# A change to a kernel

A Trainium2 kernel in raw Bass. Each change is traced through the code before it is run; then its result is given, and at the end why.

## The inputs

From the reference program:

~~~python
D_MODEL = 2048
BATCH = 1
SEQ = 256
DEPTH = 2
DEC_BATCH = 1
DEC_SEQ = 64
PAST_LEN = 128
CHUNK = 64
N_META = 16
ROPE_THETA = 10000.0
EPS = 1e-6
Q_BLOCK = 128
N_AB = (DEPTH + 1) // 2
N_CD = DEPTH // 2
A_HEADS = 8
A_KV_HEADS = 2
A_HEAD_DIM = D_MODEL // 2 // A_HEADS
IDX_HEADS = 16
IDX_DIM = 64
TOPK_MAX = 256
B_HEADS = 8
B_Q_RANK = D_MODEL // 4
B_KV_RANK = D_MODEL // 8
B_NOPE = 128
B_ROPE = 64
B_V = D_MODEL // 2 // B_HEADS
C_WIDTH = D_MODEL // 2
C_BLOCKS = 8
C_BLOCK = C_WIDTH // C_BLOCKS
CONV_W = 4
RG_C = 8.0
D_HEADS = 4
D_KDIM = D_MODEL // 2 // D_HEADS
D_VDIM = 256
D_FF = 4 * D_MODEL
AB_SPLITS = [A_HEADS * A_HEAD_DIM, A_KV_HEADS * A_HEAD_DIM, A_KV_HEADS * A_HEAD_DIM,
             IDX_HEADS * IDX_DIM, IDX_DIM, IDX_HEADS, B_Q_RANK, B_KV_RANK, B_ROPE]
AB_IN = sum(AB_SPLITS)
AB_OUT = A_HEADS * A_HEAD_DIM + B_HEADS * B_V
CD_SPLITS = [C_WIDTH, C_WIDTH, D_HEADS * D_KDIM, D_HEADS * D_KDIM, D_HEADS * D_VDIM, D_HEADS * D_VDIM]
~~~

The reference program's inputs, by name, type and shape:

~~~text
x_prompt: float32 [1, 256, 2048]
x_sample: float32 [1, 64, 2048]
cache_a_k: float32 [1, 1, 128, 2, 128]
cache_a_v: float32 [1, 1, 128, 2, 128]
cache_a_kidx: float32 [1, 1, 128, 64]
cache_b_latent: float32 [1, 1, 128, 256]
cache_b_krope: float32 [1, 1, 128, 64]
state_c_conv: float32 [1, 1, 3, 1024]
state_c_h: float32 [1, 1, 1024]
state_d_s: float32 [1, 1, 4, 256, 256]
meta_tokens: float32 [16, 2048]
norm_mix: float32 [2, 2048]
norm_mlp: float32 [2, 2048]
ab_w_in: float32 [1, 2048, 3472]
ab_w_out: float32 [1, 2048, 2048]
a_q_norm: float32 [1, 128]
a_k_norm: float32 [1, 128]
b_q_lat_norm: float32 [1, 512]
b_w_uq: float32 [1, 512, 1536]
b_kv_lat_norm: float32 [1, 256]
b_w_ukv: float32 [1, 256, 2048]
b_qn_norm: float32 [1, 128]
b_qr_norm: float32 [1, 64]
b_kn_norm: float32 [1, 128]
b_kr_norm: float32 [1, 64]
cd_w_in: float32 [1, 2048, 6144]
cd_w_out: float32 [1, 2048, 2048]
c_conv_w: float32 [1, 4, 1024]
c_conv_b: float32 [1, 1024]
c_gate_a_w: float32 [1, 8, 128, 128]
c_gate_a_b: float32 [1, 1024]
c_gate_x_w: float32 [1, 8, 128, 128]
c_gate_x_b: float32 [1, 1024]
c_lambda: float32 [1, 1024]
d_out_norm: float32 [1, 256]
mlp_w_up: float32 [2, 2048, 8192]
mlp_w_down: float32 [2, 8192, 2048]
~~~

## The kernel

This version passes the check below. Parts that the changes do not touch are left out, as marked.

~~~python
from contextlib import ExitStack
import numpy as np
import concourse.bass as bass
from concourse import mybir
F32 = mybir.dt.float32
F32R = mybir.dt.float32r
ACT = mybir.ActivationFunctionType
ALU = mybir.AluOpType
P = 128
D = 2048
KT = D // P
NS_TOK, NMETA, SEQ = 64, 16, 256
TP = NMETA + SEQ
T = NS_TOK + TP
PAST = 128
KEYS = PAST + T
CHUNK = 64
EPS = 1e-6
# ... lines 19 to 22 left out
U_UQ = U_ABIN + CU * N_ABIN
U_KN = U_UQ + 6
# ... lines 25 to 39 left out
KA, KK, WI, QI, CKV, VA, CQ, QA = 0, 2, 3, 4, 12, 14, 16, 20
CX, CG, DK, DQ, DV, DG = 0, 8, 16, 24, 32, 40
# ... lines 42 to 44 left out
SEG = [0, 208, 416, 752]
# ... lines 46 to 48 left out
TOPK_S, TOPK_P = (PAST + NS_TOK) // 4, SEQ // 4
NEG, TAKEN = -1e30, -3e38
GAIN = {}
_n = 0
# ... lines 53 to 59 stand in the diff
GAMMA = [1.0 - 2.0 ** (-5.0 - h) for h in range(4)]
def at(i, per, c):
    if i is None:
        return c
    return i * per + c
class Chain:
    def __init__(self, eng, sem):
        self.eng, self.sem, self.n = eng, sem, 0
    def mark(self, ins):
        ins.then_inc(self.sem, 1)
        self.n += 1
        return self.n
    def need(self, n):
        self.eng.wait_ge(self.sem, n)
    def link(self, ins):
        self.need(self.mark(ins))
def build(nc, x_in, wstream, gains_in, cst_in, tabs_in, adm_in, ret_in, decq_in,
# ... lines 77 to 79 left out
    with ctx:
        def sem(name):
            return ctx.enter_context(nc.semaphore(name))
        base, end = 16512, 229344
        cur = [base]
        def keep(name, shape, dt=F32):
# ... lines 86 to 89 left out
        def place(name, shape, offset, dt=F32):
            size = int(np.prod(shape[1:])) * 4
            assert offset % 32 == 0 and offset + size <= end, (name, offset, size, end)
            return nc.alloc_sbuf_tensor_at(name, shape, dt, offset=offset)
        TB = T * 4
# ... lines 95 to 100 left out
        tab = keep("tab", [P, 4, T])
        rstd = keep("rstd", [P, T])
        gains = keep("gains", [P, NGAIN])
# ... lines 104 to 112 left out
        ident, swap, ones, pairs = (cst[:, i, :] for i in range(4))
        decq = place("decq", [P, 4, NS_TOK], tab_at + 2 * TB)
        A = cur[0]
        xh = place("xh", [P, KT, T], A, F32R)
# ... lines 117 to 126 stand in the diff
        kn = place("kn", [P, 8, KEYS], B + 12 * TB)
        C = B + 28 * TB
        kpad = place("kpad", [P, 4, KEYS], C)
        C2 = C + 4 * KEYS * 4
        adm = place("adm", [P, SEG[3]], C2)
# ... lines 132 to 141 stand in the diff
        rb4 = place("rb4", [P, 4, T], W + 3 * SEG[3] * 4)
        sqm = place("sqm", [P, 4, T], W + 3 * SEG[3] * 4)
        sdr = place("sdr", [P, T], W + 3 * SEG[3] * 4 + 4 * TB)
# ... lines 145 to 147 left out
        V = W + 9 * 1024 + 4096 + 3072
        kA = place("kA", [P, 2, KEYS], V)
        kk = place("kk", [P, KEYS], V + 2 * KEYS * 4)
        vA = place("vA", [P, 4, 256], V + 3 * KEYS * 4)
# ... lines 152 to 157 stand in the diff
        mt2 = place("mt2", [P, 4, T], B + 36 * TB)
        ssq = place("ssq", [P, 4, T], W)
        sst = place("sst", [P, 4, T], W + 4 * TB)
# ... lines 161 to 183 left out
        PS = ctx.enter_context(nc.psum_tensor("PS", [P, 8, 512], F32))
        def gcol(name, i=0, rows=slice(0, P)):
            c = GAIN[name] + i
            return gains[rows, c:c + 1]
        stage_full = [sem(f"stage_full{i}") for i in range(NR)]
        hi_ready = sem("hi_ready")
        lo_ready = sem("lo_ready")
        unit_done = sem("unit_done")
        evac = sem("evac")
        const_in = sem("const_in")
        x_in_s = sem("x_in_s")
        past_in = sem("past_in")
        pad_zero = sem("pad_zero")
        xh_ready, xl_ready = sem("xh_ready"), sem("xl_ready")
# ... lines 198 to 216 stand in the diff
        sc_psum, smax, p_ready, pn_ready = sem("sc_psum"), sem("smax"), sem("p_ready"), sem("pn_ready")
# ... lines 218 to 249 left out
        X_FINAL = [0, G_MLP0, G_CDIN, G_MLP1]
# ... lines 251 to 271 stand in the diff
            for s in range(NR):
                sp.dma_start(stage[:, s, :], wstream[s]).then_inc(stage_full[s], 16)
            with sp.Fori(1, N_UNITS // NR) as i:
                for s in range(NR):
                    sp.wait_ge(lo_ready, i * NR + (s + 1 - NR))
                    sp.dma_start(stage[:, s, :], wstream[i * NR + s]).then_inc(stage_full[s], 16)
            for u in range(N_UNITS // NR * NR, N_UNITS):
                sp.wait_ge(lo_ready, u - NR + 1)
                sp.dma_start(stage[:, u % NR, :], wstream[u]).then_inc(stage_full[u % NR], 16)
        @block.scalar
        def _(act):
            ch = Chain(act, achain)
            def split(u, i=None, per=0):
                s = u % NR
                act.wait_ge(stage_full[s], at(i, 16 * per // NR, 16 * (u // NR + 1)))
                if u >= NR:
                    act.wait_ge(unit_done, at(i, per, u - NR + 1))
                act.activation(w_hi[:, s, :], stage[:, s, :], ACT.Copy).then_inc(hi_ready, 1)
# ... lines 290 to 294 left out
            def norm_prep(n):
                if n == 0:
                    act.wait_ge(x_in_s, 16)
                    act.wait_ge(const_in, 48)
                else:
                    act.wait_ge(evac, X_FINAL[n])
                for t in range(KT):
                    act.activation(xh[:, t, :], x[:, t, :], ACT.Copy,
                                   scale=gcol("norm", 16 * n + t)).then_inc(xh_ready, 1)
            def rms(n):
                def f():
                    act.wait_ge(ssum_done, n + 1)
# ... lines 307 to 329 stand in the diff
                        g = g0 + s
# ... lines 331 to 336 left out
                    if 2 <= s < 10:
# ... lines 338 to 341 left out
                        act.activation(pta[:, g % 2], PS[:, 4, :].rearrange("p (a b) -> p a b", a=4),
                                       ACT.Copy).then_inc(pta_ready, 1)
# ... lines 344 to 380 left out
            act.dma_start(kk[:, 0:PAST], past_kk).then_inc(past_in, 16)
            act.dma_start(vA[:, 0, :], past_v).then_inc(past_in, 16)
            act.dma_start(lat[:, :, 0:PAST], past_lat).then_inc(past_in, 16)
# ... lines 384 to 389 left out
            act.activation(spt[:, 1, :], spt[:, 0, :], ACT.Exp, scale=-1.0).then_inc(sp_exp, 1)
            def ab_piece(g, j):
                if g == 1:
                    if j == 4:
# ... lines 394 to 404 stand in the diff
                    if (g, j) == (gc, k + 4):
                        for h in (2 * n, 2 * n + 1):
# ... lines 407 to 410 left out
                            act.activation(rt[:, h % 2, 0:416], PS[:, b, 0:416], ACT.Relu, scale=1.0 / 32)
                            act.activation(rt[:, h % 2, 416:752], PS[:, b + 1, 0:336], ACT.Relu,
# ... lines 413 to 419 stand in the diff
                    act.activation(sdm[:, 0, :], PS[:, 7, 0:T], ACT.Sqrt, scale=1.0 / 256,
                                   bias=gcol("eps")).then_inc(latsd, 1)
                    act.wait_ge(va_psum, 1)
                    act.activation(vA[:, 2:4, :], PS[:, 5, :].rearrange("p (a b) -> p a b", a=2), ACT.Copy)
                    act.activation(vA[0:80, 1, :], PS[0:80, 6, 0:256], ACT.Copy).then_inc(tok_copied, 1)
                if g == 5 and j == 4:
                    act.wait_ge(evac, 5)
                    act.activation(sqm[:], zt[:, CQ:CQ + 4, :], ACT.Square).then_inc(latsq, 1)
                if g == 5 and j == 6:
                    act.wait_ge(latms, 2)
                    act.activation(sdm[:, 1, :], PS[:, 0, 0:T], ACT.Sqrt, scale=1.0 / 512,
                                   bias=gcol("eps")).then_inc(latsd, 1)
                if (g, j) in ((6, 4), (7, 3)):
                    if g == 6:
# ... lines 434 to 439 stand in the diff
                                   bias=gcol("eps", rows=slice(0, 8))).then_inc(qa_sd, 1)
            for g in range(N_ABIN):
                for j in range(NR, CU + NR):
                    split(U_ABIN + CU * g + j)
                    if g == 0 and j == NR + 5:
# ... lines 445 to 454 stand in the diff
                if k % 2:
                    c = k // 2
# ... lines 457 to 481 stand in the diff
                    step(U_ABOUT + CU * c, i, 2 * CU)
# ... lines 483 to 487 left out
            def gate_piece(c, j):
                g = c - 2
                if 0 <= g < 4:
                    if j == 4:
                        act.wait_ge(evac, G_CDIN + 1 + g // 2)
# ... lines 493 to 584 left out
        def _(dve):
            ch = Chain(dve, dchain)
            def split(u, i=None, per=0):
                s = u % NR
                dve.wait_ge(hi_ready, at(i, per, u + 1))
                dve.tensor_tensor(w_lo[:, s, :], stage[:, s, :], w_hi[:, s, :].bitcast(F32),
                                  ALU.subtract).then_inc(lo_ready, 1)
# ... lines 592 to 594 left out
            def norm_prep(n):
                if n:
                    dve.wait_ge(evac, X_FINAL[n])
                for t in range(KT):
                    dve.wait_ge(xh_ready, 16 * n + t + 1)
                    dve.scalar_tensor_tensor(xl[:, t, :], x[:, t, :], gcol("norm", 16 * n + t),
                                             xh[:, t, :].bitcast(F32), ALU.mult,
                                             ALU.subtract).then_inc(xl_ready, 1)
# ... lines 603 to 609 left out
            def take_scaled(u0, g, dst, i=None, su=0, sg=0):
                dve.wait_ge(unit_done, at(i, su, u0 + CU))
                dve.tensor_tensor(dst, banks(g), rstd4, ALU.mult).then_inc(evac, 1)
            def take_added(u0, g, dst, i=None, su=0, sg=0):
                dve.wait_ge(unit_done, at(i, su, u0 + CU))
# ... lines 615 to 653 stand in the diff
                        g = g0 + s
# ... lines 655 to 657 left out
                        for q in range(3):
                            src = PS[:, 2 * (g % 2) + q // 2, SEG[q] - 416 * (q // 2):SEG[q + 1] - 416 * (q // 2)]
# ... lines 660 to 722 left out
            ch.link(dve.tensor_scalar(z_, lam, -1.0, 0.0, ALU.mult, ALU.max))
            ch.link(dve.scalar_tensor_tensor(u_, u_, 2.0, z_, ALU.mult, ALU.add))
            dve.tensor_scalar(sp8[:, 0, :], u_, 8.0, None, ALU.mult).then_inc(sp_ready, 1)
# ... lines 726 to 731 stand in the diff
                    kA_, kk_ = kA[:, :, PAST:], kk[:, PAST:]
# ... lines 733 to 753 stand in the diff
                        dve.tensor_tensor(kk_, kk_, sdm[:, 0, :], ALU.mult).then_inc(k_turned, 1)
                if g in (2, 3):
# ... lines 756 to 767 stand in the diff
                            dve.wait_ge(tok_copied, 1)
                            dve.wait_ge(past_in, 80)
# ... lines 770 to 794 left out
                if g == 5 and j >= 4:
# ... lines 796 to 798 left out
                    rows = [q for q in range(3) if r < (TOPK_S if q == 0 else TOPK_P) // 8]
# ... lines 800 to 806 left out
                if g == 6 and j == 4:
                    ch.link(dve.tensor_scalar(biasA[:], acc[:], TAKEN / 2, NEG, ALU.is_gt, ALU.mult))
                    dve.tensor_tensor(biasA[:], biasA[:], adm[:], ALU.add).then_inc(bias_ready, 1)
# ... lines 810 to 828 stand in the diff
                    ab_piece(g, j)
# ... lines 830 to 848 stand in the diff
                    step(U_ABOUT + CU * c, i, 2 * CU)
# ... lines 850 to 973 left out
        def _(pe):
            def product(u, j, kt, rh, rl, first, last, bank0, m=4, i=None, su=0, width=T):
                s = u % NR
                for o in range(m):
                    c = 512 * j + P * o
                    wh, wl = w_hi[:, s, c:c + P], w_lo[:, s, c:c + P]
                    out = PS[:, bank0 + o, 0:width]
                    pe.matmul(out, wh, rh, start=first, stop=False)
                    pe.matmul(out, wh, rl, start=False, stop=False)
                    mm = pe.matmul(out, wl, rh, start=False, stop=last)
                return mm
            def chunk(u0, g, xh, xl, i=None, su=0, sg=0, need=None, hook=None):
                if g >= 2 or i is not None:
                    pe.wait_ge(evac, at(i, sg, g - 1))
                for k in range(CU):
# ... lines 989 to 995 left out
                    mm.then_inc(unit_done, 1)
# ... lines 997 to 1000 left out
            def sum_squares(n):
                def f(k=5):
# ... lines 1003 to 1005 left out
                    if n:
                        pe.wait_ge(evac, NORM_G[n])
                    for j in range(4):
# ... lines 1009 to 1032 stand in the diff
                        g = g0 + s
                        if s >= 2:
# ... lines 1035 to 1052 left out
                    if s >= 3:
# ... lines 1054 to 1059 left out
                        for q, (t0, t1_) in enumerate(QN):
                            out = PS[:, 6 + g % 2, t0:t1_]
                            n = t1_ - t0
                            full = {0: [(0, 0)], 1: [(1, 2)], 2: [(2, 2), (3, 3)]}[q]
                            pe.matmul(out, values(h, 1)[0:80], ptb[0:80, g % 2, q, 0:n], start=True,
                                      stop=False)
                            for a, (slot, k) in enumerate(full):
                                mm = pe.matmul(out, values(h, k), pta[:, g % 2, slot, 0:n], start=False,
                                               stop=a == len(full) - 1)
                        mm.then_inc(o_psum, 1)
            pe.wait_ge(const_in, 48)
# ... lines 1071 to 1078 stand in the diff
                    if (g, k) == (1, 1):
# ... lines 1080 to 1104 stand in the diff
                            pe.wait_ge(qi_turned, 2)
                            pe.wait_ge(kpad_ready, 1)
                        if n == 3:
                            pe.wait_ge(evac, 4)
# ... lines 1109 to 1130 left out
                    if (g, k) == (5, 1):
                        pe.wait_ge(evac, 5)
# ... lines 1133 to 1136 left out
                    if (g, k) in ((6, 1), (7, 0)):
                        pe.wait_ge(evac, g)
                        pe.wait_ge(qa_sq, g - 5)
                        for j in range(4):
# ... lines 1141 to 1163 stand in the diff
                    pe.wait_ge(latsd, 1)
# ... lines 1165 to 1172 left out
            pe.wait_ge(latl_ready, 1)
            pe.wait_ge(qa_turned, 1)
            for c in range(3):
                if c:
                    pe.wait_ge(qkv_evac, c)
                for k in range(2):
                    u = U_UQ + 2 * c + k
                    pe.wait_ge(lo_ready, u + 1)
                    for j in range(2):
                        kt = 2 * k + j
                        mm = product(u, j, kt, qlath[:, kt, :], qlatl[:, kt, :], kt == 0, kt == 3, 4)
# ... lines 1184 to 1216 stand in the diff
                                 stop=True)
# ... lines 1218 to 1344 left out
        def _(pool):
# ... lines 1346 to 1362 left out
            def send(dst, src):
                pool.dma_start(dst, src).then_inc(out_s, 16)
# ... lines 1365 to 1370 stand in the diff
            for slot, (src, dst) in enumerate(((0, 0), (0, 32), (32, 0), (32, 32))):
# ... lines 1372 to 1374 left out
            e.then_inc(kpad_ready, 1)
            send(k_out, kA[:, :, PAST:])
            send(kk_out, kk[:, PAST:])
            pool.wait_ge(evac, 4)
            send(v_out, zt[:, VA:VA + 2, :])
            pool.wait_ge(lat_ready, 1)
# ... lines 1381 to 1490 left out
    kdec = np.zeros((P, 4, 3), np.float32)
# ... lines 1492 to 1508 left out
def kernel(**inputs):
    import concourse.bacc as _bacc
    from concourse.bass_utils import run_bass_kernel_spmd as _run
    np_ = np
    a = {k: np_.asarray(v) for k, v in inputs.items()}
    f4 = np_.float32
    tabs, cst, adm, ret, kdec, decq = constants()
# ... lines 1516 to 1564 left out
    mkr = np_.zeros((P, 1), f4)
# ... lines 1566 to 1571 stand in the diff
        + [a["a_q_norm"][0][:, None], a["a_k_norm"][0][:, None], kkg, pair_rows(a["b_qr_norm"][0]),
           a["b_qn_norm"][0][:, None], a["b_kn_norm"][0][:, None], cols(a["b_q_lat_norm"][0]),
# ... lines 1574 to 1580 stand in the diff
    past_v = a["cache_a_v"][0, 0].reshape(PAST, 256)
    past_lat = a["cache_b_latent"][0, 0].T.reshape(2, P, PAST).transpose(1, 0, 2)
# ... lines 1583 to 1595 left out
    for name, shape in outs:
# ... lines 1597 to 1602 left out
    y, k, v, lat = rows(o["y"]), rows(o["k"]), rows(o["v"]), rows(o["lat"])
    kk = o["kk"].T
# ... lines 1605 to 1614 left out
    return tuple(np_.ascontiguousarray(z) for z in res)
~~~

## The check

Each version is built for the chip and then run in the instruction-level simulator with its race detector on. The run must end, and the outputs must be finite and agree with the reference within bounds. A version can fail by a data race, a semaphore race, a deadlock, NaN or inf, wrong values, a read of memory that it has not written, or a refusal by the build. The simulator fills memory that was never written with NaN and refuses most reads of bytes that still belong to an earlier tile.

## Change 1, to the kernel above

~~~diff
--- before.py
+++ after.py
@@ -53,7 +53,7 @@
 for _name, _w in (("norm", 64), ("aq", 1), ("ak", 1), ("kk", 1), ("qr", 1), ("qn", 1), ("kn", 1),
                   ("qlat", 4), ("kvlat", 2), ("conv_w", 32), ("conv_b", 8), ("ga_b", 8), ("gx_b", 8),
                   ("lam", 8), ("dn", 2), ("h0", 8), ("eps", 1), ("mkr", 1), ("mki", 1), ("kdec", 12),
-                  ("sel128", 15), ("sel64", 15)):
+                  ("sel128", 15), ("sel64", 15), ("selpair", 14)):
     GAIN[_name] = _n
     _n += _w
 NGAIN = _n
@@ -117,10 +117,14 @@
         xl = place("xl", [P, KT, T], A + KT * TB, F32R)
         moh = place("moh", [P, KT, T], A, F32R)
         mol = place("mol", [P, KT, T], A + KT * TB, F32R)
-        qlath = place("qlath", [P, 4, T], A + 8 * TB, F32R)
-        lath = place("lath", [P, 2, KEYS], A + 12 * TB, F32R)
-        qlatl = place("qlatl", [P, 4, T], A + 24 * TB, F32R)
-        latl = place("latl", [P, 2, KEYS], A + 28 * TB, F32R)
+        qlath = place("qlath", [P, 4, T], A, F32R)
+        qlatl = place("qlatl", [P, 4, T], A + KT * TB, F32R)
+        lath = place("lath", [P, 2, KEYS], A + 8 * TB, F32R)
+        latl = place("latl", [P, 2, KEYS], A + 8 * TB + 2 * KEYS * 4, F32R)
+        sdq = place("sdq", [P, 2, T], A + 14 * TB)
+        sqq = place("sqq", [P, 12, T], A + 20 * TB)
+        rbq = place("rbq", [P, 4, T], A + 24 * TB)
+        sdk = place("sdk", [P, KEYS], A + 28 * TB)
         B = A + 2 * KT * TB
         zt = place("zt", [P, 28, T], B)
         qb = place("qb", [P, 12, T], B)
@@ -132,10 +136,7 @@
         C3 = C2 + SEG[3] * 4
         lat = place("lat", [P, 2, KEYS], C3)
         W = C3 + 2 * KEYS * 4
-        sqb = place("sqb", [P, 2, KEYS], W)
-        sdb = place("sdb", [P, 2, KEYS], W + 2 * KEYS * 4)
-        ra = place("ra", [P, 2, T], W + 4 * KEYS * 4)
-        rb = place("rb", [P, 2, T], W + 4 * KEYS * 4 + 2 * TB)
+        sqk = place("sqk", [P, 2, 4, KEYS], W)
         acc = place("acc", [P, SEG[3]], W)
         rt = place("rt", [P, 2, SEG[3]], W + SEG[3] * 4)
         sq4 = place("sq4", [P, 4, T], W + SEG[3] * 4)
@@ -152,6 +153,7 @@
         biasA = place("biasA", [P, SEG[3]], V + 3 * KEYS * 4 + 4096)
         sdm = place("sdm", [P, 2, T], V + 3 * KEYS * 4 + 4096 + SEG[3] * 4)
         vB = place("vB", [P, 4, 1024], V)
+        pairrow = place("pairrow", [P, 4, P], V + 16384)
         hh = place("hh", [P, 16, T], B, F32R)
         hl = place("hl", [P, 16, T], B + 16 * TB, F32R)
         mt1 = place("mt1", [P, 4, T], B + 32 * TB)
@@ -198,19 +200,20 @@
         ssq_ready, ssum_done, rms_ready = sem("ssq_ready"), sem("ssum_done"), sem("rms_ready")
         dchain, achain, pchain = sem("dchain"), sem("achain"), sem("pchain")
         hh_ready, hl_ready, hsq_done = sem("hh_ready"), sem("hl_ready"), sem("hsq_done")
-        sq_ready, msq_ready, sd_ready = sem("sq_ready"), sem("msq_ready"), sem("sd_ready")
-        ab_ready, rot_ready, turned = sem("ab_ready"), sem("rot_ready"), sem("turned")
         latsq, latms, latsd, lat_ready, lath_ready, latl_ready = (
             sem("latsq"), sem("latms"), sem("latsd"), sem("lat_ready"), sem("lath_ready"),
             sem("latl_ready"))
         va_psum, tok_copied = sem("va_psum"), sem("tok_copied")
-        k_sq, k_ab, k_psum, k_sd, k_rinv, k_turned = (sem("k_sq"), sem("k_ab"), sem("k_psum"), sem("k_sd"),
+        k_sq, k_ms, k_psum, k_sd, k_rinv, k_turned = (sem("k_sq"), sem("k_ms"), sem("k_psum"), sem("k_sd"),
                                                       sem("k_rinv"), sem("k_turned"))
-        qi_ab, qi_psum, qi_turned = sem("qi_ab"), sem("qi_psum"), sem("qi_turned")
-        qa_sq, qa_ms, qa_sd, qa_rinv, qa_bc, qa_ab, qa_sw, qa_turned = (
-            sem("qa_sq"), sem("qa_ms"), sem("qa_sd"), sem("qa_rinv"), sem("qa_bc"), sem("qa_ab"),
-            sem("qa_sw"), sem("qa_turned"))
-        kpad_ready = sem("kpad_ready")
+        qi_turned = sem("qi_turned")
+        qa_sq, qa_ms, qa_sd, qa_rinv, qa_bc, qa_turned = (
+            sem("qa_sq"), sem("qa_ms"), sem("qa_sd"), sem("qa_rinv"), sem("qa_bc"), sem("qa_turned"))
+        qb_sq, qb_ms, qb_sd, qb_rinv, qb_bc, qb_turned = (
+            sem("qb_sq"), sem("qb_ms"), sem("qb_sd"), sem("qb_rinv"), sem("qb_bc"), sem("qb_turned"))
+        kn_sq, kn_ms, kn_sd, kn_rinv, kn_bc, kn_turned = (
+            sem("kn_sq"), sem("kn_ms"), sem("kn_sd"), sem("kn_rinv"), sem("kn_bc"), sem("kn_turned"))
+        kpad_ready, pair_ready = sem("kpad_ready"), sem("pair_ready")
         idx_psum, relu_ready, idx_added, bias_ready = (sem("idx_psum"), sem("relu_ready"),
                                                        sem("idx_added"), sem("bias_ready"))
         qkv_evac = sem("qkv_evac")
@@ -251,21 +254,6 @@
         NORM_G = [G_ABIN, G_MLP0, G_CDIN, G_MLP1]
         def SB(n):
             return 4 * (1 - NORM_G[n] % 2) + 3
-        def turn_tasks():
-            b = [dict(src=qb[:, c, :], dst=qb[:, c, :], g=gcol("qn"), m=ones, n=128, tab=None)
-                 for c in range(8)]
-            b += [dict(src=qb[:, 8 + c, :], dst=qb[:, 8 + c, :], g=gcol("qr"), m=pairs, n=64, tab=2)
-                  for c in range(4)]
-            b += [dict(src=kn[:, c, :], dst=kn[:, c, :], g=gcol("kn"), m=ones, n=128, tab=None)
-                  for c in range(8)]
-            ni = ri = 0
-            for j, t in enumerate(b):
-                t["j"], t["ni"], t["ri"] = j, ni, ri
-                t["w"] = KEYS if t["dst"].shape[-1] == KEYS else T
-                ni += bool(t["n"])
-                ri += t["tab"] is not None
-            return b
-        TURN_B = turn_tasks()
         IDX_AT = [(3, 4), (3, 5), (3, 6)] + [(4, k) for k in range(5)]
         @block.sync
         def _(sp):
@@ -307,23 +295,6 @@
                     act.activation(rstd[:], PS[:, SB(n), 0:T], ACT.Sqrt, scale=1.0 / D,
                                    bias=gcol("eps")).then_inc(rms_ready, 1)
                 return f
-            def turn(tasks):
-                prev = None
-                for t in tasks + [None]:
-                    if t is not None and t["n"]:
-                        ni, w = t["ni"], t["w"]
-                        if ni >= 2:
-                            act.wait_ge(msq_ready, ni - 1)
-                        act.activation(sqb[:, ni % 2, 0:w], t["src"], ACT.Square).then_inc(sq_ready, 1)
-                    if prev is not None:
-                        p = prev
-                        if p["n"]:
-                            act.wait_ge(msq_ready, p["ni"] + 1)
-                            if p["j"] >= 2:
-                                act.wait_ge(turned, p["j"] - 1)
-                            act.activation(sdb[:, p["ni"] % 2, 0:p["w"]], PS[:, p["ni"] % 2, 0:p["w"]],
-                                           ACT.Sqrt, scale=1.0 / p["n"], bias=gcol("eps")).then_inc(sd_ready, 1)
-                    prev = t
             def attend(g0, h0):
                 for s in range(8 + 3):
                     if s < 8:
@@ -394,11 +365,11 @@
                         act.wait_ge(evac, 1)
                         act.activation(sq4[:, 0:3], zt[:, 0:3, :], ACT.Square).then_inc(k_sq, 1)
                     if j == 6:
-                        act.wait_ge(k_psum, 1)
+                        act.wait_ge(k_ms, 1)
                         act.activation(sdr[0:8], PS[0:8, 0, 0:T], ACT.Sqrt, bias=gcol("eps", rows=slice(0, 8))
                                        ).then_inc(k_sd, 1)
                     if j == 8:
-                        act.wait_ge(k_psum, 2)
+                        act.wait_ge(k_psum, 1)
                         act.activation(wiT[:].rearrange("p a b -> p (a b)"), PS[:, 0, 0:48],
                                        ACT.Copy).then_inc(tok_copied, 1)
                 for n, (gc, k) in enumerate(IDX_AT):
@@ -413,7 +384,7 @@
                                            scale=1.0 / 32).then_inc(relu_ready, 1)
                 if g == 4 and j == 9:
                     act.wait_ge(evac, 4)
-                    act.wait_ge(qi_psum, 2)
+                    act.wait_ge(qi_turned, 2)
                     act.activation(sqm[:, 0:2, :], zt[:, CKV:CKV + 2, :], ACT.Square).then_inc(latsq, 1)
                 if g == 4 and j == 10:
                     act.wait_ge(latms, 1)
@@ -434,6 +405,12 @@
                         act.wait_ge(idx_added, 16)
                     act.wait_ge(evac, g)
                     act.activation(sq4[:], zt4[:, g - 1], ACT.Square).then_inc(qa_sq, 1)
+                if g == 6 and j == 8:
+                    act.wait_ge(lat_ready, 2)
+                    act.wait_ge(past_in, 80)
+                    act.activation(qlath[:], zt[:, CQ:CQ + 4, :], ACT.Copy).then_inc(lath_ready, 1)
+                if g == 6 and j == 11:
+                    act.activation(lath[:], lat[:], ACT.Copy).then_inc(lath_ready, 1)
                 if (g, j) in ((6, 6), (7, 4)):
                     act.wait_ge(qa_ms, g - 5)
                     act.activation(sdr[0:8], PS[0:8, 4 * (1 - g % 2), 0:T], ACT.Sqrt,
@@ -445,10 +422,6 @@
                         rms(0)()
                     ab_piece(g, j)
             ab_piece(7, 3)
-            act.wait_ge(lat_ready, 2)
-            act.wait_ge(past_in, 80)
-            act.activation(qlath[:], zt[:, CQ:CQ + 4, :], ACT.Copy)
-            act.activation(lath[:], lat[:], ACT.Copy).then_inc(lath_ready, 1)
             for k in range(6):
                 split(U_UQ + 4 + k)
                 ab_piece(7, 4 + k)
@@ -457,25 +430,31 @@
                     act.wait_ge(unit_done, U_UQ + 2 * c + 2)
                     if c == 0:
                         act.wait_ge(k_turned, 2)
+                    act.activation(sqq[:, 4 * c:4 * c + 4], PS[:, 4:8, 0:T], ACT.Square).then_inc(qb_sq, 1)
                     act.activation(qb[:, 4 * c:4 * c + 4, :], PS[:, 4:8, 0:T], ACT.Copy).then_inc(qkv_evac, 1)
+            act.wait_ge(qb_ms, 1)
+            act.activation(sdq[0:8], PS[0:8, 0:2, 0:T], ACT.Sqrt, bias=gcol("eps", rows=slice(0, 8))
+                           ).then_inc(qb_sd, 1)
             attend(0, 0)
             for c in range(2):
                 split(U_KN + 4 + c)
                 act.wait_ge(unit_done, U_KN + c + 1)
                 if c == 0:
                     act.wait_ge(out_s, 64)
-                act.activation(kn[:, 4 * c:4 * c + 4, :], PS[:, 4 * c:4 * c + 4, 0:KEYS],
-                               ACT.Copy).then_inc(qkv_evac, 1)
+                act.activation(kn[:, 4 * c:4 * c + 4, :], PS[:, 0:4, 0:KEYS], ACT.Copy)
+                act.activation(sqk[:, c], PS[:, 0:4, 0:KEYS], ACT.Square).then_inc(kn_sq, 1)
             for c in range(2):
                 split(U_V + 4 + c)
                 act.wait_ge(unit_done, U_V + c + 1)
                 dst = vB[:, :, 512 * c:512 * c + 512]
-                act.activation(dst[0:80, 1, :], PS[0:80, 4 * c + 1, :], ACT.Copy)
-                act.activation(dst[:, 0, :], PS[:, 4 * c, :], ACT.Copy)
-                act.activation(dst[:, 2:4, :], PS[:, 4 * c + 2:4 * c + 4, :], ACT.Copy).then_inc(qkv_evac, 1)
-            act.wait_ge(qkv_evac, 7)
-            turn(TURN_B)
-            act.wait_ge(turned, len(TURN_B))
+                act.activation(dst[0:80, 1, :], PS[0:80, 1, :], ACT.Copy)
+                act.activation(dst[:, 0, :], PS[:, 0, :], ACT.Copy)
+                act.activation(dst[:, 2:4, :], PS[:, 2:4, :], ACT.Copy).then_inc(qkv_evac, 1)
+                if c == 0:
+                    act.wait_ge(kn_ms, 1)
+                    act.activation(sdk[0:8], PS[0:8, 4, 0:KEYS], ACT.Sqrt, bias=gcol("eps", rows=slice(0, 8))
+                                   ).then_inc(kn_sd, 1)
+            act.wait_ge(kn_turned, 2)
             attend(8, 8)
             with act.Fori(0, 2) as i:
                 for c in range(2):
@@ -615,39 +594,6 @@
                 dve.tensor_tensor(dst, banks(g), dst, ALU.add).then_inc(evac, 1)
             x4 = x[:].rearrange("p (c m) t -> p c m t", m=4)
             z24 = z2[:].rearrange("p (c m) t -> p c m t", m=4)
-            def turn(tasks):
-                prev = None
-                for t in tasks + [None]:
-                    if t is not None and t["tab"] is not None:
-                        ri, k = t["ri"], t["tab"]
-                        if ri >= 2:
-                            dve.wait_ge(rot_ready, ri - 1)
-                        if t["g"] is None:
-                            dve.tensor_tensor(ra[:, ri % 2, :], t["src"], tab[:, k, :], ALU.mult)
-                            dve.tensor_tensor(rb[:, ri % 2, :], t["src"], tab[:, k + 1, :],
-                                              ALU.mult).then_inc(ab_ready, 1)
-                        else:
-                            dve.scalar_tensor_tensor(ra[:, ri % 2, :], t["src"], t["g"], tab[:, k, :],
-                                                     ALU.mult, ALU.mult)
-                            dve.scalar_tensor_tensor(rb[:, ri % 2, :], t["src"], t["g"], tab[:, k + 1, :],
-                                                     ALU.mult, ALU.mult).then_inc(ab_ready, 1)
-                    if prev is not None:
-                        p = prev
-                        if p["n"]:
-                            sd = sdb[:, p["ni"] % 2, 0:p["w"]]
-                            dve.wait_ge(sd_ready, p["ni"] + 1)
-                            ch.link(dve.reciprocal(sd, sd))
-                            if p["tab"] is None:
-                                dve.scalar_tensor_tensor(p["dst"], p["src"], p["g"], sd, ALU.mult,
-                                                         ALU.mult).then_inc(turned, 1)
-                            else:
-                                dve.wait_ge(rot_ready, p["ri"] + 1)
-                                dve.tensor_tensor(p["dst"], PS[:, 2 + p["ri"] % 2, 0:T], sd,
-                                                  ALU.mult).then_inc(turned, 1)
-                        else:
-                            dve.wait_ge(rot_ready, p["ri"] + 1)
-                            dve.tensor_copy(p["dst"], PS[:, 2 + p["ri"] % 2, 0:T]).then_inc(turned, 1)
-                    prev = t
             def attend(g0, h0, bias, scale):
                 for s in range(8 + 3):
                     if s < 8:
@@ -726,6 +672,13 @@
             dve.tensor_scalar(sp8[:, 1, :], u_, -8.0, None, ALU.mult).then_inc(sp_ready, 1)
             def tabb(k, n):
                 return tab[:, k, :].unsqueeze(1).to_broadcast([P, n, T])
+            def half_sines(out, q, k, side, gain=None):
+                a, b = (slice(0, 64), slice(64, P)) if side == 0 else (slice(64, P), slice(0, 64))
+                n = q.shape[1]
+                tb = tab[a, k + 1, :].unsqueeze(1).to_broadcast([64, n, T])
+                if gain is None:
+                    return ch.mark(dve.tensor_tensor(out[b], q[a], tb, ALU.mult))
+                return ch.mark(dve.scalar_tensor_tensor(out[b], q[a], gcol(gain, rows=a), tb, ALU.mult, ALU.mult))
             def ab_piece(g, j):
                 side = PS[:, 4 * (1 - g % 2):4 * (1 - g % 2) + 4, 0:T]
                 if g == 1:
@@ -733,21 +686,23 @@
                     if j == 4:
                         dve.wait_ge(evac, 1)
                         ka = zt[:, KA:KA + 2, :]
-                        dve.scalar_tensor_tensor(kA_, ka, gcol("ak"), tabb(0, 2), ALU.mult, ALU.mult)
-                        dve.scalar_tensor_tensor(rb4[:, 0:2], ka, gcol("ak"), tabb(1, 2), ALU.mult, ALU.mult)
-                        dve.scalar_tensor_tensor(kk_, zt[:, KK, :], gcol("kk"), tab[:, 2, :], ALU.mult, ALU.mult)
-                        dve.scalar_tensor_tensor(rb4[:, 2], zt[:, KK, :], gcol("kk"), tab[:, 3, :], ALU.mult,
-                                                 ALU.mult).then_inc(k_ab, 1)
+                        half_sines(rb4[:, 0:2], ka, 0, 0, "ak")
+                        half_sines(rb4[:, 0:2], ka, 0, 1, "ak")
+                        ch.mark(dve.scalar_tensor_tensor(kA_, ka, gcol("ak"), tabb(0, 2), ALU.mult, ALU.mult))
+                    if j == 5:
+                        k_ = zt[:, KK:KK + 1, :]
+                        half_sines(rb4[:, 2:3], k_, 2, 0, "kk")
+                        half_sines(rb4[:, 2:3], k_, 2, 1, "kk")
+                        ch.link(dve.scalar_tensor_tensor(kk_, zt[:, KK, :], gcol("kk"), tab[:, 2, :], ALU.mult,
+                                                         ALU.mult))
+                        ch.mark(dve.tensor_tensor(kA_, kA_, rb4[:, 0:2], ALU.add))
+                        ch.mark(dve.tensor_tensor(kk_, kk_, rb4[:, 2], ALU.add))
                     if j == 6:
-                        dve.wait_ge(k_psum, 1)
-                        dve.wait_ge(k_ab, 1)
-                        dve.tensor_tensor(kA_, kA_, PS[:, 1:3, 0:T], ALU.add)
-                        dve.tensor_tensor(kk_, kk_, PS[:, 3, 0:T], ALU.add)
                         dve.wait_ge(k_sd, 1)
                         dve.reciprocal(sdr[0:8], sdr[0:8]).then_inc(k_rinv, 1)
                     if j == 8:
-                        dve.wait_ge(k_psum, 2)
-                        dve.wait_ge(k_rinv, 1)
+                        dve.wait_ge(k_psum, 1)
+                        ch.need(ch.n)
                         dve.tensor_tensor(kA_, kA_, PS[:, 1:3, 0:T], ALU.mult).then_inc(k_turned, 1)
                         ch.link(dve.tensor_scalar(sdm[:, 0, :], PS[:, 3, 0:T], gcol("mkr"), gcol("mki"),
                                                   ALU.mult, ALU.add))
@@ -756,12 +711,15 @@
                     q4 = zt4[:, g - 1]
                     if j == 4:
                         dve.wait_ge(evac, g)
-                        dve.tensor_tensor(rb4[:], q4, tabb(3, 4), ALU.mult)
-                        dve.tensor_tensor(q4, q4, tabb(2, 4), ALU.mult).then_inc(qi_ab, 1)
+                        half_sines(rb4, q4, 2, 0)
+                    if j == 5:
+                        half_sines(rb4, q4, 2, 1)
                     if j == 6:
-                        dve.wait_ge(qi_psum, g - 1)
-                        dve.wait_ge(qi_ab, g - 1)
-                        dve.tensor_tensor(q4, q4, side, ALU.add).then_inc(qi_turned, 1)
+                        ch.need(ch.n)
+                        ch.mark(dve.tensor_tensor(q4, q4, tabb(2, 4), ALU.mult))
+                    if j == 7:
+                        ch.need(ch.n)
+                        dve.tensor_tensor(q4, q4, rb4[:], ALU.add).then_inc(qi_turned, 1)
                 for n, (gc, k) in enumerate(IDX_AT):
                     if (g, j) == (gc, k + 5):
                         if n == 0:
@@ -810,19 +768,27 @@
                 if g < 6:
                     return
                 q4 = zt4[:, g - 1]
+                if (g, j) in ((6, 4), (7, 3)):
+                    dve.wait_ge(evac, g)
+                    half_sines(rb4, q4, 0, 0, "aq")
+                if (g, j) in ((6, 5), (7, 3)):
+                    half_sines(rb4, q4, 0, 1, "aq")
                 if (g, j) in ((6, 6), (7, 4)):
                     dve.wait_ge(qa_sd, g - 5)
                     dve.reciprocal(sdr[0:8], sdr[0:8]).then_inc(qa_rinv, 1)
-                if (g, j) in ((6, 8), (7, 6)):
+                    ch.need(ch.n)
+                    ch.mark(dve.scalar_tensor_tensor(q4, q4, gcol("aq"), tabb(0, 4), ALU.mult, ALU.mult))
+                if (g, j) in ((6, 7), (7, 5)):
+                    ch.need(ch.n)
+                    ch.mark(dve.tensor_tensor(q4, q4, rb4[:], ALU.add))
+                if (g, j) in ((6, 9), (7, 6)):
                     dve.wait_ge(qa_bc, g - 5)
-                    dve.wait_ge(evac, g)
-                    ch.link(dve.scalar_tensor_tensor(q4, q4, gcol("aq"), side, ALU.mult, ALU.mult))
-                    dve.tensor_tensor(rb4[:], q4, tabb(1, 4), ALU.mult)
-                    dve.tensor_tensor(q4, q4, tabb(0, 4), ALU.mult).then_inc(qa_ab, 1)
-                if (g, j) in ((6, 11), (7, 9)):
-                    dve.wait_ge(qa_sw, g - 5)
-                    dve.wait_ge(qa_ab, g - 5)
-                    dve.tensor_tensor(q4, q4, side, ALU.add).then_inc(qa_turned, 1)
+                    ch.need(ch.n)
+                    dve.tensor_tensor(q4, q4, side, ALU.mult).then_inc(qa_turned, 1)
+                if g == 6 and j == 10:
+                    dve.wait_ge(lath_ready, 1)
+                    dve.tensor_tensor(qlatl[:], zt[:, CQ:CQ + 4, :], qlath[:].bitcast(F32),
+                                      ALU.subtract).then_inc(latl_ready, 1)
             for g in range(N_ABIN):
                 for j in range(NR, CU + NR):
                     split(U_ABIN + CU * g + j)
@@ -830,19 +796,41 @@
                 if g == 0:
                     rms(0)
                 take_scaled(U_ABIN + CU * g, g, zt4[:, g])
-            dve.wait_ge(lath_ready, 1)
-            dve.tensor_tensor(qlatl[:], zt[:, CQ:CQ + 4, :], qlath[:].bitcast(F32), ALU.subtract)
-            dve.tensor_tensor(latl[:], lat[:], lath[:].bitcast(F32), ALU.subtract).then_inc(latl_ready, 1)
+            ab_piece(7, 3)
             for k in range(6):
                 split(U_UQ + 4 + k)
                 ab_piece(7, 4 + k)
+                if k == 3:
+                    dve.wait_ge(lath_ready, 2)
+                    dve.tensor_tensor(latl[:], lat[:], lath[:].bitcast(F32), ALU.subtract).then_inc(latl_ready, 1)
+            dve.wait_ge(qb_sd, 1)
+            dve.reciprocal(sdq[0:8], sdq[0:8]).then_inc(qb_rinv, 1)
             dve.wait_ge(bias_ready, 1)
             attend(0, 0, biasA, 128 ** -0.5)
-            for u in range(4):
-                split(U_KN + 4 + u)
-            dve.wait_ge(qkv_evac, 7)
-            turn(TURN_B)
-            dve.wait_ge(turned, len(TURN_B))
+            for c in range(3):
+                if c < 2:
+                    split(U_KN + 4 + c)
+                dve.wait_ge(qb_bc, c + 1)
+                q4 = qb[:, 4 * c:4 * c + 4, :]
+                e = dve.scalar_tensor_tensor(q4, q4, gcol("qn" if c < 2 else "qr"), PS[:, 4:8, 0:T], ALU.mult,
+                                             ALU.mult)
+                e.then_inc(qb_turned, 1)
+            split(U_KN + 6)
+            dve.wait_ge(qb_turned, 3)
+            half_sines(rbq, q4, 2, 0)
+            half_sines(rbq, q4, 2, 1)
+            ch.need(ch.n)
+            ch.link(dve.tensor_tensor(q4, q4, tabb(2, 4), ALU.mult))
+            dve.tensor_tensor(q4, q4, rbq[:], ALU.add).then_inc(qb_turned, 1)
+            dve.wait_ge(kn_sd, 1)
+            dve.reciprocal(sdk[0:8], sdk[0:8]).then_inc(kn_rinv, 1)
+            split(U_KN + 7)
+            for c in range(2):
+                dve.wait_ge(kn_bc, c + 1)
+                k4 = kn[:, 4 * c:4 * c + 4, :]
+                dve.scalar_tensor_tensor(k4, k4, gcol("kn"), PS[:, 4 * (1 - c):4 * (1 - c) + 4, 0:KEYS], ALU.mult,
+                                         ALU.mult).then_inc(kn_turned, 1)
+            dve.wait_ge(kn_turned, 2)
             attend(8, 8, adm, 192 ** -0.5)
             with dve.Fori(0, 2) as i:
                 for c in range(2):
@@ -1009,24 +997,6 @@
                         mm = pe.matmul(PS[:, SB(n), 0:T], ones, ssq[:, j, :], start=j == 0, stop=j == 3)
                     mm.then_inc(ssum_done, 1)
                 return f
-            def turn(tasks):
-                for t in tasks:
-                    w = t["w"]
-                    if t["n"]:
-                        ni = t["ni"]
-                        pe.wait_ge(sq_ready, ni + 1)
-                        if ni >= 2:
-                            pe.wait_ge(sd_ready, ni - 1)
-                        pe.matmul(PS[:, ni % 2, 0:w], t["m"], sqb[:, ni % 2, 0:w], start=True,
-                                  stop=True).then_inc(msq_ready, 1)
-                    if t["tab"] is not None:
-                        ri = t["ri"]
-                        pe.wait_ge(ab_ready, ri + 1)
-                        if t["j"] >= 2 and ri >= 2:
-                            pe.wait_ge(turned, t["j"] - 1)
-                        out = PS[:, 2 + ri % 2, 0:T]
-                        pe.matmul(out, ident, ra[:, ri % 2, :], start=True, stop=False)
-                        pe.matmul(out, swap, rb[:, ri % 2, :], start=False, stop=True).then_inc(rot_ready, 1)
             def attend(g0, scores, values):
                 for s in range(8 + 3):
                     if s < 8:
@@ -1071,8 +1041,8 @@
             def sel(kind, j):
                 c = GAIN[kind] + 7 - j
                 return gains[:, c:c + 8]
-            def spread(out, j):
-                return pe.matmul(out, ident[0:8, j:j + 1].to_broadcast([8, P]), sdr[0:8], start=True, stop=True)
+            def spread(out, j, rows):
+                return pe.matmul(out, ident[0:8, j:j + 1].to_broadcast([8, P]), rows, start=True, stop=True)
             def ab_side(g):
                 def hook(k):
                     bank = 4 * (1 - g % 2)
@@ -1080,25 +1050,17 @@
                         pe.wait_ge(evac, 1)
                         pe.wait_ge(k_sq, 1)
                         for j, kind in enumerate(("sel128", "sel128", "sel64")):
-                            pe.matmul(PS[0:8, 0, 0:T], sel(kind, j), sq4[:, j, :], start=j == 0, stop=j == 2)
-                        pe.wait_ge(k_ab, 1)
-                        for j in range(3):
-                            mm = pe.matmul(PS[:, 1 + j, 0:T], swap, rb4[:, j, :], start=True, stop=True)
-                        mm.then_inc(k_psum, 1)
+                            mm = pe.matmul(PS[0:8, 0, 0:T], sel(kind, j), sq4[:, j, :], start=j == 0,
+                                           stop=j == 2)
+                        mm.then_inc(k_ms, 1)
                     if (g, k) == (1, 3):
                         pe.wait_ge(k_rinv, 1)
                         for j in range(3):
-                            spread(PS[:, 1 + j, 0:T], j)
+                            spread(PS[:, 1 + j, 0:T], j, sdr[0:8])
                         for q, (t0, _, _) in enumerate(QT):
                             mm = pe.transpose(PS[:, 0, 16 * q:16 * q + 16], zt[0:16, WI, t0:t0 + P],
                                               ident[0:16, 0:16])
                         mm.then_inc(k_psum, 1)
-                    if g in (2, 3) and k == 1:
-                        pe.wait_ge(evac, g)
-                        pe.wait_ge(qi_ab, g - 1)
-                        for j in range(4):
-                            mm = pe.matmul(PS[:, bank + j, 0:T], swap, rb4[:, j, :], start=True, stop=True)
-                        mm.then_inc(qi_psum, 1)
                     if (g, k) in IDX_AT:
                         n = IDX_AT.index((g, k))
                         if n == 0:
@@ -1141,23 +1103,16 @@
                             mm = pe.matmul(PS[0:8, bank, 0:T], sel("sel128", j), sq4[:, j, :], start=j == 0,
                                            stop=j == 3)
                         mm.then_inc(qa_ms, 1)
-                    if (g, k) in ((6, 3), (7, 1)):
+                    if (g, k) in ((6, 3), (7, 2)):
                         pe.wait_ge(qa_rinv, g - 5)
                         for j in range(4):
-                            mm = spread(PS[:, bank + j, 0:T], j)
+                            mm = spread(PS[:, bank + j, 0:T], j, sdr[0:8])
                         mm.then_inc(qa_bc, 1)
-                    if (g, k) in ((6, 6), (7, 4)):
-                        pe.wait_ge(qa_ab, g - 5)
-                        for j in range(4):
-                            mm = pe.matmul(PS[:, bank + j, 0:T], swap, rb4[:, j, :], start=True, stop=True)
-                        mm.then_inc(qa_sw, 1)
                 return hook
             for g in range(N_ABIN):
                 if g == 2:
                     pe.wait_ge(k_turned, 2)
                     pe.wait_ge(tok_copied, 1)
-                if g == 3:
-                    pe.wait_ge(qi_turned, 1)
                 if g == 4:
                     pe.wait_ge(relu_ready, 6)
                 if g == 5:
@@ -1184,33 +1139,70 @@
                     mm.then_inc(unit_done, 1)
                     ab_side(7)(2 * c + k)
             pe.wait_ge(qa_turned, 2)
+            pe.wait_ge(qb_sq, 3)
+            for j in range(8):
+                pe.matmul(PS[0:8, 0, 0:T], sel("sel128", j), sqq[:, j, :], start=j == 0, stop=j == 7)
+            for j in range(4):
+                c = GAIN["selpair"] + 6 - 2 * j
+                mm = pe.matmul(PS[0:8, 1, 0:T], gains[:, c:c + 8], sqq[:, 8 + j, :], start=j == 0, stop=j == 3)
+            mm.then_inc(qb_ms, 1)
+            pe.wait_ge(qb_sd, 1)
             pe.wait_ge(qkv_evac, 3)
             def scores_a(h, out, t0, k0, k1):
                 return pe.matmul(out, zt[:, QA + h, t0:t0 + P], kA[:, h // 4, k0:k1], start=True, stop=True)
             attend(0, scores_a, lambda h, k: vA[:, k, P * (h // 4):P * (h // 4) + P])
             pe.wait_ge(mol_ready, 8)
-            for c in range(2):
-                u = U_KN + c
-                pe.wait_ge(lo_ready, u + 1)
-                for j in range(2):
-                    mm = product(u, j, j, lath[:, j, :], latl[:, j, :], j == 0, j == 1, 4 * c, width=KEYS)
-                mm.then_inc(unit_done, 1)
-            for c in range(2):
+            def spread_qb(c):
+                if c:
+                    pe.wait_ge(qb_turned, c)
+                for j in range(4):
+                    if c < 2:
+                        mm = spread(PS[:, 4 + j, 0:T], 4 * c + j, sdq[0:8, 0, :])
+                    else:
+                        mm = pe.matmul(PS[:, 4 + j, 0:T], pairrow[0:8, j], sdq[0:8, 1, :], start=True, stop=True)
+                mm.then_inc(qb_bc, 1)
+            def values_b(c):
                 u = U_V + c
                 s = u % NR
                 pe.wait_ge(lo_ready, u + 1)
-                pe.wait_ge(qkv_evac, 4 + c)
                 for k, (a, b) in enumerate(KTILE):
-                    out = PS[0:b - a, 4 * c + k, :]
+                    out = PS[0:b - a, k, :]
                     for j in range(2):
                         wh, wl = w_hi[:, s, 512 * j:512 * j + 512], w_lo[:, s, 512 * j:512 * j + 512]
                         pe.matmul(out, lath[:, j, a:b], wh, start=j == 0, stop=False)
                         pe.matmul(out, latl[:, j, a:b], wh, start=False, stop=False)
                         mm = pe.matmul(out, lath[:, j, a:b], wl, start=False, stop=j == 1)
                 mm.then_inc(unit_done, 1)
-            pe.wait_ge(qkv_evac, 7)
-            turn(TURN_B)
-            pe.wait_ge(turned, len(TURN_B))
+            pe.wait_ge(qb_rinv, 1)
+            pe.wait_ge(pair_ready, 1)
+            pe.wait_ge(latl_ready, 2)
+            for c in range(2):
+                spread_qb(c)
+                u = U_KN + c
+                pe.wait_ge(lo_ready, u + 1)
+                if c:
+                    pe.wait_ge(kn_sq, c)
+                for j in range(2):
+                    mm = product(u, j, j, lath[:, j, :], latl[:, j, :], j == 0, j == 1, 0, width=KEYS)
+                mm.then_inc(unit_done, 1)
+            spread_qb(2)
+            pe.wait_ge(kn_sq, 2)
+            values_b(0)
+            pe.wait_ge(qb_turned, 3)
+            for j in range(8):
+                mm = pe.matmul(PS[0:8, 4, 0:KEYS], sel("sel128", j), sqk[:, j // 4, j % 4, :], start=j == 0,
+                               stop=j == 7)
+            mm.then_inc(kn_ms, 1)
+            pe.wait_ge(qkv_evac, 4)
+            values_b(1)
+            pe.wait_ge(kn_rinv, 1)
+            for c in range(2):
+                if c:
+                    pe.wait_ge(qkv_evac, 5)
+                for j in range(4):
+                    mm = spread(PS[:, 4 * (1 - c) + j, 0:KEYS], 4 * c + j, sdk[0:8])
+                mm.then_inc(kn_bc, 1)
+            pe.wait_ge(kn_turned, 2)
             def scores_b(h, out, t0, k0, k1):
                 pe.matmul(out, qb[:, h, t0:t0 + P], kn[:, h, k0:k1], start=True, stop=False)
                 return pe.matmul(out, qb[:, 8 + h // 2, t0:t0 + P], kpad[:, 2 + h % 2, k0:k1], start=False,
@@ -1365,6 +1357,11 @@
                 outs[0] += 16
             pool.memset(kpad[:], 0.0).then_inc(pad_zero, 1)
             sum_squares(0)
+            pool.wait_ge(const_in, 48)
+            for j in range(4):
+                e = pool.tensor_copy(pairrow[0:8, j].rearrange("p (r e f) -> p r e f", r=2, e=2),
+                                     ident[0:8, 2 * j:2 * j + 2].unsqueeze(1).unsqueeze(3).to_broadcast([8, 2, 2, 32]))
+            e.then_inc(pair_ready, 1)
             pool.wait_ge(k_turned, 2)
             pool.wait_ge(pad_zero, 1)
             pool.wait_ge(past_in, 80)
@@ -1566,6 +1563,8 @@
     mkr[32:64] = mkr[96:128] = 1
     sel = np_.zeros((P, 2, 15), f4)
     sel[:, 0, 7] = 1 / 128
+    selp = np_.zeros((P, 14), f4)
+    selp[:, 6], selp[:, 7] = (1 - mkr[:, 0]) / 64, mkr[:, 0] / 64
     sel[:, 1, 7] = mkr[:, 0] / 64
     gains = np_.concatenate(
         [cols(n) for n in norms]
@@ -1574,7 +1573,7 @@
            cols(a["b_kv_lat_norm"][0])]
         + [cols(a["c_conv_w"][0][j]) for j in range(4)]
         + [cols(a[n][0]) for n in ("c_conv_b", "c_gate_a_b", "c_gate_x_b", "c_lambda", "d_out_norm", "state_c_h")]
-        + [np_.full((P, 1), EPS, f4), mkr, np_.where(mkr > 0, 0, 1).astype(f4), kdec, sel.reshape(P, 30)], 1)
+        + [np_.full((P, 1), EPS, f4), mkr, np_.where(mkr > 0, 0, 1).astype(f4), kdec, sel.reshape(P, 30), selp], 1)
     past_k = a["cache_a_k"][0, 0].transpose(2, 1, 0)
     idx, rope = a["cache_a_kidx"][0, 0].T, a["cache_b_krope"][0, 0].T
     past_kk = np_.concatenate([idx[:32], rope[:32], idx[32:], rope[32:]], 0)
~~~

### Trace

1. The diff in order.
- GAIN gains `selpair`, 14 columns.
- Places: qlath A, qlatl A+16TB, lath A+8TB, latl right after it, sdq A+14TB, sqq A+20TB, rbq A+24TB, sdk A+28TB, sqk W, pairrow V+16384.
- Semaphores: swap ones removed; k_ms, qb_*, kn_*, pair_ready added.
- `turn` goes from ACT, DVE and PE.
- ACT: k_ms, the sqm guard, qlath/lath moved into g=6, squares in UQ, new KN/V evacuation.
- DVE: `half_sines`, reordered q/k rotation, new B stage.
- PE: swap matmuls gone, `spread` takes rows, qb/kn sums and spreads.
- Pool: pairrow copies. Host: `selp`.

2. Sizes. TB = 1344 and KEYS = 464, so lath and latl take 3712 bytes each. From A+10752 they end at A+18176, below sdq at A+18816. sdq ends at A+16TB. sqq ends at A+32TB = B. sqk is 14848 bytes, below V-W = 16384. pairrow starts exactly where vB ends. Other left-out names near V+16384 are not visible. The full total cannot be formed.

3. Does qlath overwrite live xh? Units hold two K tiles and NR = 4. ACT at (6,8) follows `split`, which waits until g=6 unit 4 is done. qlath covers tiles 0..3, last read by unit 1, and g=6 is the last chunk. qlatl waits `lath_ready` 1 and covers xl tiles 0..3. lath at (6,11) follows unit 7. latl waits `lath_ready` 2, hence also unit 7. The early placement is ordered. PE starts UQ after `latl_ready` 1, which covers qlath and qlatl, and uses lath/latl after `latl_ready` 2.

4. g=1 rotation. `half_sines` writes rb4 rows 64..127 from rows 0..63 and the reverse. Both inputs start on the same partition, and the gain uses the same rows. The old product was also formed at the source row before the swap. At j=5 `ch.link` on kk_ waits for the whole chain, so rb4 and kA_ are complete before both adds. At j=8 `ch.need(ch.n)` covers the adds before the multiply. PE reads sdr only after `k_rinv`; bank 0 is overwritten only after `k_sd` led to `k_rinv`.

5. g=2,3: halves at j=4 and 5, `need`, cosine, `need`, add, `qi_turned`. PE lost `wait_ge(evac, g)` at (3,1); is bank 0..3 free for index scores at (3,4)? Its wait for `qi_turned` 2 follows DVE's `wait_ge(evac, 3)`, which closes it. DVE (3,7) needs only unit 3, so PE waiting after unit 4 makes no cycle. ACT writes sqm, an alias of rb4, after `qi_turned` 2.

6. g=6: half at (6,4), half at (6,5). In-place cosine at (6,6) follows `qa_sd`, hence `qa_ms` and ACT's Square read. Add at 7, multiply by banks 4..7 at 9 after `qa_bc` 1. The rb4 write moves from j=8 to j=4; the sqm read it must follow is PE's `latms` 2, which reaches DVE through `latsd` 2, whose DVE wait lies in left-out lines. Likewise the line that raises `lat_ready` to 2 is left out, so ACT's wait at (6,8) is not fully checked.

7. g=7. ACT and DVE both call (7,3). PE after UQ unit 0 needs `evac` 7 and `qa_sq` 2, both issued. DVE (7,4) gives `qa_rinv` 2 at k=0; PE hook 2 gives `qa_bc` 2; DVE (7,6) at k=2 consumes it. PE unit 2 needs `qkv_evac` 1, which ACT gives at k=1 after unit 1. No cycle. Rotation before the rstd multiply is equal, since rstd is per token and head.

8. UQ squares. sqq overlays xl tiles 4..15, finished. PE sums after `qb_sq` 3 and `qa_turned` 2, into banks 0 and 1. ACT writes sdq, and PE waits `qb_sd` before attend reuses the banks. attend(0) writes mol 4..7 over sqq 0..3: DVE waits `qb_sd` first, so PE has read them. moh 0..3 over qlath is behind the same chain. moh 0..7 ends at A+8TB, leaving lath and sdq intact.

9. Selectors. For j=0 the window is selp columns 6..13, for j=3 columns 0..7. Columns 6 and 7 land on rows 2j and 2j+1, with (1-mkr)/64 and mkr/64. pairrow[p,(r,e,f)] = ident[p,2j+e], and e=1 is rows 32..63 and 96..127, matching mkr. Host order appends selp last, matching GAIN. Pool touches SBUF only, after `const_in` 48; PE waits `pair_ready`.

10. B stage on PE. spread_qb(0) fills banks 4..7, KN 0 fills 0..3. c=1 waits `qb_turned` 1 and `kn_sq` 1. spread_qb(2) waits 2. V 0 waits `kn_sq` 2. The kn sum in bank 4 waits `qb_turned` 3. V 1 waits `qkv_evac` 4 (3 from UQ, 1 from V 0). kn spread 0 into 4..7 follows `kn_rinv`, so ACT has read bank 4; spread 1 into 0..3 waits `qkv_evac` 5. DVE reads 4..7 for c=0 and 0..3 for c=1, which matches `4 * (1 - c)`.

11. Cycle test. DVE split(U_KN+5) needs ACT's, which needs KN unit 1, which needs `qb_turned` 1 already given. DVE split(U_KN+6) needs V unit 0. ACT's `kn_ms` wait needs `qb_turned` 3, issued before that split. DVE split(U_KN+7) needs V unit 1, which needs only `qkv_evac` 4. Everything advances.

12. Rope of qb: DVE waits its own `qb_turned` 3, writes rbq, `need`, links the cosine, adds. Attend's PE read of qb 8..11 rests on `kn_turned` 2, raised by later DVE work; the Trainium skill's PSUM page says the VectorE queue is strict FIFO. rbq and sdk lie in mol 8..15, rewritten only after `kn_turned`. sqk over the W scratch follows `mol_ready` 8 through `unit_done`. vB over kA and biasA keeps `out_s` 64 ahead of it.

13. Weighing: no printed line shows a fault. The riskiest new access is qlath written over xh during g=6, closed by `split`'s `unit_done` wait at j=8. Residual doubt sits in left-out lines: who raises `lat_ready` 2, and what else lives past V+16384. The forecast is a pass.

Verdict before the run: it passes the check (chance of passing: 82 in 100).

### Result

The version passed the check.

## Why change 1 passed

A near version failed with a data race:

~~~text
RaceCondition: Single-core race (core 0)
WRITE(zt_79) without proper synchronization with prior op READ(zt_79) which is DVE instruction #77, but this WRITE is only synchronized with DVE instructions through #75.
Prior Instruction I-3002 : DVE TensorTensor wait:S[evac]>=2 out=[dt.float32@rb4_89_set+86016:[[1344, 64], [1, 1344]]] in=[dt.float32@zt_79_set+1344:[[9408, 64], [1, 1344]], dt.float32@tab_54_set+1008:[[1344, 64], [0, 4], [1, 336]]] op=AluOpType.mult 
[cut]
~~~

From that version to this one:

~~~diff
--- before.py
+++ after.py
@@ -678,6 +678,6 @@
                 tb = tab[a, k + 1, :].unsqueeze(1).to_broadcast([64, n, T])
                 if gain is None:
-                    return dve.tensor_tensor(out[b], q[a], tb, ALU.mult)
-                return dve.scalar_tensor_tensor(out[b], q[a], gcol(gain, rows=a), tb, ALU.mult, ALU.mult)
+                    return ch.mark(dve.tensor_tensor(out[b], q[a], tb, ALU.mult))
+                return ch.mark(dve.scalar_tensor_tensor(out[b], q[a], gcol(gain, rows=a), tb, ALU.mult, ALU.mult))
             def ab_piece(g, j):
                 side = PS[:, 4 * (1 - g % 2):4 * (1 - g % 2) + 4, 0:T]
@@ -714,6 +714,7 @@
                         half_sines(rb4, q4, 2, 0)
                     if j == 5:
-                        ch.mark(half_sines(rb4, q4, 2, 1))
+                        half_sines(rb4, q4, 2, 1)
                     if j == 6:
+                        ch.need(ch.n)
                         ch.mark(dve.tensor_tensor(q4, q4, tabb(2, 4), ALU.mult))
                     if j == 7:
@@ -772,8 +773,9 @@
                     half_sines(rb4, q4, 0, 0, "aq")
                 if (g, j) in ((6, 5), (7, 3)):
-                    ch.mark(half_sines(rb4, q4, 0, 1, "aq"))
+                    half_sines(rb4, q4, 0, 1, "aq")
                 if (g, j) in ((6, 6), (7, 4)):
                     dve.wait_ge(qa_sd, g - 5)
                     dve.reciprocal(sdr[0:8], sdr[0:8]).then_inc(qa_rinv, 1)
+                    ch.need(ch.n)
                     ch.mark(dve.scalar_tensor_tensor(q4, q4, gcol("aq"), tabb(0, 4), ALU.mult, ALU.mult))
                 if (g, j) in ((6, 7), (7, 5)):
@@ -817,5 +819,6 @@
             dve.wait_ge(qb_turned, 3)
             half_sines(rbq, q4, 2, 0)
-            ch.mark(half_sines(rbq, q4, 2, 1))
+            half_sines(rbq, q4, 2, 1)
+            ch.need(ch.n)
             ch.link(dve.tensor_tensor(q4, q4, tabb(2, 4), ALU.mult))
             dve.tensor_tensor(q4, q4, rbq[:], ALU.add).then_inc(qb_turned, 1)
~~~

The place closest to breaking is the in-place cosine `dve.tensor_tensor(q4, q4, tabb(2, 4), ALU.mult)` at j=6. `half_sines` still reads the uncosined q4 at j=4 and j=5, so the overwrite must follow both reads. Two things in the code ensure it: `half_sines` returns `ch.mark(...)`, and `ch.need(ch.n)` stands before the cosine.

The near version had no `need` there, and left the j=4 half unmarked. Its message names that half: a wait on `evac>=2`, input `zt_79_set+1344` (four slots of 336, so `zt4[:, 1]`, g=2), output at element offset 86016 = 64 × 1344 (a row of rb4 is 4 × 336 elements), so rows 64 onward of rb4, which is side 0. The write is cut off; it is likely the j=6 cosine, ordered only through #75 while the read is #77.

The deciding rule comes from the message: DVE program order alone does not order a write after an earlier DVE read. The skill pages call the VectorE queue strict FIFO and say the DRAIN does not make a same-engine read-after-write safe; they do not measure this write-after-read, so the effect on a chip is not run. The same edits guard `(6, 6)`/`(7, 4)` and the rbq stage; no run shows the near version failing there.

The trace in hindsight. The forecast was right. Step 5 holds the deciding order, "halves at j=4 and 5, `need`, cosine", but never says the `need` guards q4 reads against the in-place write. Step 6 orders the cosine after ACT's Square and omits DVE's own half reads. Step 13 ranks qlath over xh as riskiest.

Step 11 is false in "which needs only `qkv_evac` 4": `values_b(1)` also waits `lo_ready` at U_V + 2, and stands behind `pe.wait_ge(qb_turned, 3)` on PE. Both are already supplied, so no cycle follows.

Steps 2 and 6 rested partly on left-out lines: names past V+16384, the DVE wait on `latsd` 2 and the raise of `lat_ready` to 2. The pass settles those doubts for the simulator.

To carry over. When a change splits a rotation into separate reads of a tensor and then scales that tensor in place on the same Vector queue, check that a wait or an explicit drain covers every one of those reads before the in-place write.
